# Two-layer trunk: sequence mixers and grouped sixteen-expert mixture-of-experts layers

A Trainium2 kernel in Tile, and a series of changes to it. Each change is traced through the code, then its result is given.

Each layer runs a mixer and then a mixture of 16 experts over 512 rows; an expert takes three weight chunks, two for the hidden halves and one for the way down. The chunks pass through a ring of nine: four in `rawA`, three in `moer`, one in `spare` and one as four quarter tiles of tag `sh` in `split`. TensorE multiplies, ScalarE and VectorE gate and evacuate, and GpSimd gathers rows and adds results into `self.acc` in DRAM; rows of an expert beyond 128 go through `more` and `overflow`. The eight PSUM banks are shared out by tag: two each of `acc`, `s` and `pt`, one each of `x` and `o`. Slot releases are tracked per tile, and `InOrder` adds issue-order edges for TensorE, ScalarE, VectorE and, in `out_second` and `Moe.run`, GpSimd.

## The inputs

The reference program's inputs, by name, type and shape:

~~~text
x: float32 [1, 512, 1024]
rel_bias: float32 [32, 8]
ln_g: float32 [2, 2, 1024]
ln_b: float32 [2, 2, 1024]
ab_w_in: float32 [1, 1024, 3592]
ab_gate_b: float32 [1, 8]
ab_conv: float32 [1, 4, 1024]
ab_head_norm: float32 [1, 512]
ab_w_out: float32 [1, 1024, 1024]
c_w_in: float32 [1, 1024, 2584]
c_gate_b: float32 [1, 24]
c_cmp_pos: float32 [1, 2, 32, 128]
c_cmp_w1: float32 [1, 2, 4096, 256]
c_cmp_w2: float32 [1, 2, 256, 128]
c_w_out: float32 [1, 1024, 1024]
moe_wr_g: float32 [2, 1024, 4]
moe_br_g: float32 [2, 4]
moe_wr_e: float32 [2, 4, 1024, 4]
moe_br_e: float32 [2, 4, 4]
moe_w_gate: float32 [2, 16, 1024, 512]
moe_w_up: float32 [2, 16, 1024, 512]
moe_w_down: float32 [2, 16, 512, 1024]
~~~

## The kernel

This version passes the check below. Parts that the changes do not touch are left out, as marked.

~~~python
import math
from contextlib import ExitStack
import concourse.bass as bass
import concourse.tile as tile
from concourse import mybir
from concourse._compat import with_exitstack
F32 = mybir.dt.float32
F32R = mybir.dt.float32r
BF16 = mybir.dt.bfloat16
I32 = mybir.dt.int32
AF = mybir.ActivationFunctionType
OP = mybir.AluOpType
AX = mybir.AxisListType
ORDERED = (mybir.EngineType.PE, mybir.EngineType.Activation, mybir.EngineType.DVE)
PSUM = bass.MemoryType.PSUM
DRAM = bass.MemoryType.DRAM
S, D, P = 512, 1024, 128
NB = S // P
KT = D // P
E, H = 16, 512
ALPHA = math.sqrt(2.0)
EPS = 1e-5
BIG = 1e30
NY = 640
OOB = 2048.0
POFF = [0, 128, 384, 768]
RING, RA, SPLITS = 9, 4, 4
def view(ap, offset, dims):
    return bass.AP(tensor=ap.tensor, offset=ap.offset + offset, ap=dims)
def mid(ap, n):
    return ap[:, None, :].to_broadcast([ap.shape[0], n, ap.shape[1]])
def last(ap, n):
    return ap.unsqueeze(len(ap.shape)).to_broadcast(list(ap.shape) + [n])
class Stream:
    def __init__(self, k):
        self.k = k
        self.chunks = []
        self.raw = {}
        self.parts = {}
    def add(self, aps):
        n = len(self.chunks)
        self.chunks += list(aps)
        return list(range(n, len(self.chunks)))
    def load(self, n, pool, queue=None, tag="raw"):
        if n >= len(self.chunks) or n in self.raw:
            return
        queue = queue or self.k.nc.sync
        if tag == "raw":
            t = pool.tile([P, 4096], F32, name="raw")
            self.raw[n] = [t[:, q * 1024:(q + 1) * 1024] for q in range(4)]
            for i in range(2):
                queue.dma_start(t[:, i * 2048:(i + 1) * 2048], self.chunks[n][:, i * 2048:(i + 1) * 2048])
        else:
            self.raw[n] = [pool.tile([P, 1024], F32, name=tag) for _ in range(4)]
            for q, t in enumerate(self.raw[n]):
                queue.dma_start(t, self.chunks[n][:, q * 1024:(q + 1) * 1024])
    def high(self, n, q, engine=None):
        k = self.k
        h = k.split.tile([P, 1024], F32R, name="sh")
# ... lines 60 to 65 left out
    def low(self, n, q, engine=None):
        h = self.parts[n, q][0]
        lo = self.k.split.tile([P, 1024], F32R, name="sl")
        self.parts[n, q] = (h, lo)
        r = self.raw[n][q]
        (engine or self.k.nc.vector).tensor_tensor(lo, r, h.bitcast(F32), op=OP.subtract)
    def split(self, n, q):
        if n < len(self.chunks) and (n, q) not in self.parts:
            self.high(n, q)
            self.low(n, q)
    def get(self, n, q):
        return self.parts[n, q]
class Kern:
    pass
def mm3(nc, out, lh, ll, rh, rl, start, stop):
    nc.tensor.matmul(out, lh, rh, start=start, stop=False)
    nc.tensor.matmul(out, lh, rl, start=False, stop=False)
    nc.tensor.matmul(out, ll, rh, start=False, stop=stop)
def rsqrt(k, v, n, tag):
    nc = k.nc
    y = k.small.tile([P, n], F32, name=tag + "y", bufs=2)
    nc.scalar.activation(y, v, AF.Sqrt, bias=k.eps)
    nc.vector.reciprocal(y, y)
    return y
def halves(t):
    return [t[:, w * 512:w * 512 + 512] for w in range(2)]
def ln_stats(k, x, st=None):
    nc = k.nc
    if st is None:
        st = k.small.tile([P, 2, 6], F32, name="lnst", bufs=2)
        for w in range(2):
            nc.vector.bn_stats(st[:, w], x[w])
    mv = k.small.tile([P, 2], F32, name="lnmv", bufs=2)
    nc.vector.bn_aggr(mv, st.rearrange("p a b -> p (a b)"))
    r = k.small.tile([P, 1], F32, name="lnr", bufs=2)
# ... lines 101 to 110 left out
def ln_scale(k, x, t, mv, r, shared=False):
# ... lines 112 to 115 left out
    b = k.small.tile([P, 1], F32, name="lnb", bufs=2)
    nc.vector.scalar_tensor_tensor(b, mv[:, 0:1], -1.0, r, op0=OP.mult, op1=OP.mult)
    for w in range(1 if shared else 2):
        nc.scalar.activation(t[:, w * 512:w * 512 + 512], x[w], AF.Identity, bias=b, scale=r)
def ln_affine(k, t, gb, shared=False):
    nc = k.nc
    c = [slice(w * 512, w * 512 + 512) for w in range(2)]
    for w in range(2):
        nc.vector.tensor_tensor(t[:, c[w]], t[:, c[w]], gb[:, 0, c[w]], op=OP.mult)
    for w in range(2):
        eng = nc.vector if shared and w else nc.gpsimd
        eng.tensor_tensor(t[:, c[w]], t[:, c[w]], gb[:, 1, c[w]], op=OP.add)
class InOrder:
    def __init__(self, k, engines=ORDERED):
        self.k = k
        self.before = {}
        self.engines = engines
    def __enter__(self):
        self.bb = self.k.nc.cur_bb
        self.start = len(self.bb.bb.instructions)
    def __exit__(self, *exc):
# ... lines 137 to 139 left out
        def follow(i, name):
            k.tc.add_manual_dep(i, name, info, reason="issue order")
# ... lines 142 to 150 left out
def bank(k, name):
    return k.ps.tile([P, 512], F32, name=name, bufs={"acc": 2, "s": 2, "pt": 2, "x": 1, "o": 1}[name])
def sbank(k):
    k.turn = (k.turn + 1) % 3
    return bank(k, "x" if k.turn == 2 else "s")
# ... lines 156 to 189 left out
def run(steps):
    for f in steps:
        f()
# ... lines 193 to 221 left out
def out_first(k, n, yh, yl, xsrc, xslot, tt):
    nc = k.nc
    x = {}
    def evac(tb, w, c, ps):
        j, u = divmod(tb, 2)
        if (u, w) == (0, 0):
            x[j] = xslot.tile([P, 2, D], F32, name="s")
            nc.gpsimd.dma_start(x[j], view(xsrc, j * 256 * D, [[D, P], [P * D, 2], [1, D]]))
            tt.append(k.s["de"[j]].tile([P, 2, D], F32, name="s"))
        nc.vector.scalar_tensor_tensor(tt[j][:, u, c], x[j][:, u, c], ALPHA, ps, op0=OP.mult, op1=OP.add)
    return out_blocks(k, n, yh, yl, evac)
def out_second(k, n, yh, yl, tt, which, moe):
    nc = k.nc
    gb = k.s["a"].tile([P, 2, D], F32, name="s")
# ... lines 236 to 238 left out
    def evac(tb, w, c, ps):
        nc.vector.tensor_tensor(rows[tb][:, c], rows[tb][:, c], ps, op=OP.add)
        if w == 0:
            st[tb] = k.small.tile([P, 2, 6], F32, name="lnst", bufs=2)
        nc.vector.bn_stats(st[tb][:, w], rows[tb][:, c])
# ... lines 244 to 270 left out
def small_proj(k, w, m, xh, xl):
    nc = k.nc
    t = k.p5.tile([P, 2, KT, m], F32R, name="p5")
# ... lines 274 to 280 left out
def softmax(k, Pt, i, sp, bias, mul=None):
# ... lines 282 to 284 left out
    st = k.small.tile([P, 2], F32, name="smx", bufs=8)
# ... lines 286 to 293 left out
def turned(k, Pt, kb):
# ... lines 295 to 299 left out
    pt = k.w2.tile([P, 512], F32, name="w2k")
# ... lines 301 to 323 left out
def raw_halves(k):
    t = k.rawA.tile([P, 2, 4, S], F32R, name="raw")
    return t[:, 0], t[:, 1]
def bias_tables(k, a):
    nc = k.nc
    t = k.s["d"].tile([32, 4, NY], F32, name="s")
    rb = k.small.tile([32, 8], F32, name="rb")
# ... lines 331 to 341 left out
def bias_tile(k, which, h):
    t = k.bt.tile([P, 512], F32, name="bt")
    k.nc.gpsimd.dma_start(t, view(k.rows[h], which * P * NY + P - 1, [[NY - 1, P], [1, 512]]))
    return t
def transposed(k, t, hi, lo=None, groups=(0, 1)):
    nc = k.nc
    n = t.shape[0]
    for g in groups:
        pp = k.ps.tile([P, 4, P], F32, name="pt", bufs=2)
# ... lines 351 to 355 left out
def mixer_ab(k, a, moe, prefetch):
# ... lines 357 to 359 left out
    def slot(n, shape=(P, 4, S), dtype=F32):
        return k.s[n].tile(list(shape), dtype, name="s")
    for n in ch[0:2]:
        t = k.rawA.tile([P, 4096], F32, name="raw")
# ... lines 364 to 368 left out
    def loadnext(i):
        if i < len(ch):
            st.load(ch[i], k.rawA)
    cw = small.tile([P, 8, 4], F32, name="convw")
    nc.gpsimd.dma_start(cw, a["convw"])
    wg = k.p5.tile([P, KT, 36], F32, name="p5")
# ... lines 375 to 377 left out
    gbias = small.tile([36, 1], F32, name="gbias")
    nc.gpsimd.dma_start(gbias[0:4], view(a["ab_gate_b"], 0, [[1, 4], [1, 1]]))
    nc.gpsimd.dma_start(gbias[32:36], view(a["ab_gate_b"], 4, [[1, 4], [1, 1]]))
    xs = [(k.xa.tile([P, 4, S], F32R, name="h"), k.xa.tile([P, 4, S], F32R, name="l")),
          raw_halves(k)]
    XH = [xs[kt // 4][0][:, kt % 4] for kt in range(KT)]
    XL = [xs[kt // 4][1][:, kt % 4] for kt in range(KT)]
    bqk = [slot("a"), slot("b")]
    cx = [k.ya.tile([P, 4, S], F32, name=n) for n in "hl"]
    def conv(c):
        def evac(eb, ps):
            x = cx[c][:, eb]
            nc.scalar.copy(x, ps)
            y = k.w2.tile([P, 512], F32, name="w2k")
# ... lines 392 to 396 left out
            th = k.w2.tile([P, 512], F32, name="w2k")
# ... lines 398 to 428 left out
    g4 = k.e8.tile([4, 4, S], F32, name="s")
    li, lf, t, M = (g4[:, j] for j in range(4))
    nc.scalar.activation(li, g[0:4], AF.Identity, bias=gbias[0:4])
    fz = k.w2.tile([36, S], F32, name="w2k")
# ... lines 433 to 450 left out
    pc = k.ps.tile([P, 2, NB, 4], F32, name="pt", bufs=2)
# ... lines 452 to 454 left out
    cols = small.tile([P, 2, NB, 4], F32, name="gcols")
    nc.vector.tensor_copy(cols, pc)
    bias_tables(k, a)
    hgb = k.w2.tile([P, 512], F32, name="w2k")
    nc.gpsimd.dma_start(hgb, view(a["ab_head_norm"], 0, [[0, P], [1, 512]]))
    og = slot("d")
    def ev_o(tb, ps):
        nc.scalar.activation(og[:, tb], ps, AF.Tanh, scale=0.5)
        nc.vector.scalar_tensor_tensor(og[:, tb], og[:, tb], 1.0, hgb, op0=OP.add, op1=OP.mult)
# ... lines 464 to 467 left out
    def mlstm_head(h):
        mb = bank(k, "o")
        nc.tensor.matmul(mb, k.ident[0:4, h:h + 1].to_broadcast([4, P]), M, start=True, stop=True)
        W = []
        for sb in range(NB):
# ... lines 473 to 476 left out
            w = k.w2.tile([P, 512], F32, name="w2k")
# ... lines 478 to 490 left out
    ya = (k.ya.tile([P, 4, S], F32R, name="h"), k.ya.tile([P, 4, S], F32R, name="l"))
    def mlstm_end():
        r = small.tile([P, 4, NB], F32, name="mr")
        mv = small.tile([P, 4, NB, 2], F32, name="mmv")
        bs = small.tile([P, 4, NB, 6], F32, name="mbs")
        v = small.tile([P, 4, NB], F32, name="mvv")
# ... lines 497 to 514 left out
    def mlstm_out(tb):
        pp = k.ps.tile([P, 4, P], F32, name="pt", bufs=2)
        for h in range(4):
            nc.tensor.transpose(pp[:, h], num[:, h, tb, 0:128], k.ident)
        c = slice(tb * P, (tb + 1) * P)
        nc.scalar.copy(ya[0][:, :, c], pp)
        nc.vector.tensor_tensor(ya[1][:, :, c], pp, ya[0][:, :, c].bitcast(F32), op=OP.subtract)
    for h in range(4):
        mlstm_head(h)
    aq = k.e8.tile([P, 4, S], F32, name="s")
# ... lines 525 to 538 left out
    class Unit:
        def __init__(self, h):
            self.h, self.hp, self.half = h, h // 2, slice(h % 2 * 64, h % 2 * 64 + 64)
        def scores(self, i):
            if i == NB - 1:
                self.bt = bias_tile(k, 0, self.h)
                self.Pt = k.p5.tile([P, 1280], F32, name="p5")
# ... lines 546 to 550 left out
        def turn(self, kb):
            return turned(k, self.Pt, kb) if kb < NB else None
# ... lines 553 to 560 left out
        def end(self):
            if self.h == 1:
                yx.extend(k.xa.tile([P, 4, S], F32R, name=n) for n in "hl")
# ... lines 564 to 572 left out
def mixer_c(k, a, xs, pre, vv, moe, prefetch):
# ... lines 574 to 576 left out
    XH = [xs[kt // 4][0][:, kt % 4] for kt in range(KT)]
    XL = [xs[kt // 4][1][:, kt % 4] for kt in range(KT)]
    def slot(n, shape=(P, 4, S), dtype=F32):
        return k.s[n].tile(list(shape), dtype, name="s")
    def loadnext(i):
        if i < len(ch):
            st.load(ch[i], k.rawA)
    wg = k.p5.tile([P, KT, 24], F32, name="p5")
    nc.gpsimd.dma_start(wg, a["cg"])
    gbias = small.tile([24, 1], F32, name="gbc")
    nc.gpsimd.dma_start(gbias, view(a["c_gate_b"], 0, [[1, 24], [1, 1]]))
    pos = small.tile([P, 2, 32], F32, name="cpos")
    nc.gpsimd.dma_start(pos, a["cpos"])
    w2 = k.w2.tile([P, 2, 2, P], F32, name="w2k")
    nc.gpsimd.dma_start(w2, a["cw2"])
    fold = small.tile([P, 64], F32, name="fold")
# ... lines 593 to 598 left out
    gs = k.w2.tile([24, S], F32, name="w2k")
    nc.scalar.activation(gs, g[:24], AF.Identity, bias=gbias)
    pg = k.ps.tile([P, NB, 24], F32, name="pt", bufs=2)
    for tb in range(NB):
        nc.tensor.transpose(pg[:, tb], gs[:, tb * P:(tb + 1) * P], k.ident[:24, :24])
    gates = small.tile([P, NB, 24], F32, name="gates")
# ... lines 605 to 608 left out
    for kv in range(2):
# ... lines 610 to 616 left out
        bb = [k.ya.tile([P, 16, P], F32R, name=n) for n in "hl"]
# ... lines 618 to 635 left out
        h2 = k.w2.tile([P, 256], F32, name="w2k")
        nc.scalar.copy(h2, ps[:, :256])
        pf = k.ps.tile([P, 2, 64], F32, name="pt", bufs=2)
        for hb in range(2):
            nc.tensor.matmul(pf[:, hb, :62], h2[:, hb * P:(hb + 1) * P], fold[:, :62], start=True, stop=True)
        u = k.w2.tile([P, 2, 62], F32, name="w2k")
        nc.scalar.copy(u, pf[:, :, :62])
        t = k.w2.tile([P, 2, 62], F32, name="w2k")
# ... lines 644 to 650 left out
        if kv == 0:
            for hb in range(2):
                nc.tensor.matmul(pc[:, :62], w2[:, 0, hb], u[:, hb], start=hb == 0, stop=hb == 1)
            kc = small.tile([P, 2, 31], F32, name="kcmp")
            nc.vector.tensor_copy(kc, pc[:, :62].rearrange("p (g n) -> p g n", g=2))
        else:
            vc = small.tile([31, 2, P], F32, name="vcmp")
# ... lines 658 to 666 left out
    qt = [slot("d"), k.e8.tile([P, 4, S], F32, name="s")]
# ... lines 668 to 671 left out
    ya = [k.ya.tile([P, 4, S], F32R, name=n) for n in "hl"]
# ... lines 673 to 676 left out
    class Unit:
        def __init__(self, h, br):
            self.h, self.br, self.g = h, br, h // 4
        def scores(self, i):
            h, br = self.h, self.br
            if i == NB - 1:
                self.Pt = k.p5.tile([P, 1280], F32, name="p5")
                if br == 0:
                    head["bt"] = bias_tile(k, 1, h)
                    head["pc"] = small.tile([P, NB, 32], F32, name="pc", bufs=1)
# ... lines 687 to 697 left out
            s2 = small.tile([P, 2], F32, name="smc", bufs=4)
# ... lines 699 to 707 left out
        def turn(self, kb):
            if kb < NB:
                return turned(k, self.Pt, kb)
            if self.br:
                return None
            pp = bank(k, "pt")
            for i in range(NB):
                nc.tensor.transpose(pp[:31, P * i:P * i + P], head["pc"][:, i, :31], k.ident)
            pt = k.w2.tile([P, 512], F32, name="w2k")
            nc.scalar.copy(pt[:31], pp[:31])
            return pt
        def times(self, kb, pt):
            if (self.br, kb) == (0, 0):
                head["o"] = bank(k, "o")
            o = head["o"]
            if kb < NB:
                c = 256 * self.br + self.g * P
                nc.tensor.matmul(o[:, P * kb:], vv[:, kb, c:c + P], pt[:, :512 - P * kb], start=(self.br, kb) == (0, 0),
                                 stop=(self.br, kb) == (1, NB - 1))
            elif self.br == 0:
                nc.tensor.matmul(o, vc[:, self.g], pt[:31], start=False, stop=False)
        def end(self):
            if self.br == 0:
                return
            if self.h == 4:
                yx.extend(k.xa.tile([P, 4, S], F32R, name=n) for n in "hl")
# ... lines 734 to 743 left out
class Moe:
    def __init__(self, k, a, layer):
        self.k, self.a, self.layer = k, a, layer
        nc = k.nc
        self.h = k.hmid[layer]
        self.acc = k.hacc[layer]
        self.last = 3 * E - 2 + layer
        self.wr = k.keep.tile([P, KT, 20], F32, name="wr")
        nc.gpsimd.dma_start(self.wr, a["wr"][layer])
        self.br = k.keep.tile([P, 20], F32, name="br")
        nc.gpsimd.dma_start(self.br, view(a["br"], layer * 20, [[0, P], [1, 20]]))
        self.lg = k.keep.tile([P, NB, 5, 4], F32, name="lg")
        self.pay = k.keep.tile([P, NB, 16, 4], F32R, name="rpay")
        for tb in range(NB):
            nc.gpsimd.tensor_copy(self.pay[:, tb, :, 0:2], k.tok[:, tb:tb + 1, None].to_broadcast([P, 16, 2]))
    def prepare(self):
        k, nc = self.k, self.k.nc
        gbt = k.small.tile([P, 2, KT], F32, name="gbt")
        nc.gpsimd.dma_start(gbt, self.a["gbt"][2 * self.layer])
        pb = bank(k, "o")
        for kt in range(KT):
            nc.tensor.matmul(pb[:, :20], gbt[:, 1, kt:kt + 1].to_broadcast([P, P]), self.wr[:, kt], start=kt == 0,
                             stop=kt == KT - 1)
        nc.vector.tensor_tensor(self.br, self.br, pb[:, :20], op=OP.add)
        nc.vector.tensor_tensor(self.wr, self.wr, last(gbt[:, 0], 20), op=OP.mult)
    def turn(self, tb, t):
        k = self.k
        if tb == 0:
            self.hT = k.s["b"].tile([P, 2, KT, P], F32, name="s")
        hT = self.hT[:, tb % 2]
        transposed(k, t, (hT[:, 0:4], hT[:, 4:8]))
    def logits(self, tb):
        k, nc = self.k, self.k.nc
        pl = bank(k, "ox"[tb % 2])
        for kt in range(KT):
            nc.tensor.matmul(pl[:, :20], self.hT[:, tb % 2, kt], self.wr[:, kt], start=kt == 0, stop=kt == KT - 1)
        nc.vector.tensor_tensor(self.lg[:, tb].rearrange("p a b -> p (a b)"), pl[:, :20], self.br, op=OP.add)
    def save(self, tb, t):
        self.k.nc.sync.dma_start(self.h[tb * P:(tb + 1) * P, :], t)
    def scaled(self, tb, t):
        k, nc = self.k, self.k.nc
        if tb % 2 == 0:
            self.ha = k.s["c"].tile([P, 2, D], F32, name="s")
        nc.scalar.activation(self.ha[:, tb % 2], t, AF.Copy, scale=ALPHA)
        nc.sync.dma_start(self.acc[tb * P:(tb + 1) * P, :], self.ha[:, tb % 2])
    def route(self):
        k, nc = self.k, self.k.nc
        sm = k.small
        beats = sm.tile([P, NB * 5, 16], BF16, name="beats")
# ... lines 793 to 801 left out
        rank = sm.tile([P, NB, 5, 4], F32, name="rank")
        nc.vector.tensor_reduce(rank.rearrange("p t g e -> p (t g) e"),
                                beats.rearrange("p a (i j) -> p a i j", i=4), axis=AX.X, op=OP.add)
        ohg = sm.tile([P, NB, 4], F32, name="ohg")
        nc.vector.tensor_scalar(ohg, rank[:, :, 0], 0.5, None, op0=OP.is_lt)
        A = sm.tile([P, NB, 16], BF16, name="ra")
        Ag = A.rearrange("p t (g e) -> p t g e", g=4)
        nc.vector.scalar_tensor_tensor(Ag, rank[:, :, 1:5], 1.5, last(ohg, 4), op0=OP.is_lt, op1=OP.mult)
        pp = k.ps.tile([P, 8, 16], F32, name="pt", bufs=2)
        for tb in range(NB):
            for u in range(tb):
                nc.tensor.matmul(pp[:, tb], k.ones, A[:, u], start=u == 0, stop=False)
            nc.tensor.matmul(pp[:, tb], k.before, A[:, tb], start=tb == 0, stop=True)
        for tb in range(NB):
            nc.tensor.matmul(pp[:, 4], k.ones, A[:, tb], start=tb == 0, stop=tb == NB - 1)
        self.pos = k.keep.tile([P, NB, 16], F32, name="rpos")
        nc.vector.tensor_tensor(self.pos, pp[:, 0:4], A, op=OP.mult)
        self.cnt = k.keep.tile([P, 16], I32, name="rcnt")
        flags = k.keep.tile([P, 4], I32, name="rfl")
        ox = self.ox.rearrange("p a b -> p (a b)")
        over = ox[:, 124:188].rearrange("p (a e) -> p a e", a=4)
        def later():
# ... lines 824 to 832 left out
            self.few = k.moe.tile([P, 2, E], F32, name="few", bufs=1)
# ... lines 834 to 841 left out
        def weights(ex):
            nc.scalar.activation(ex, ex, AF.Exp)
            self.wt = k.keep.tile([P, NB, 16], F32, name="rwt")
# ... lines 845 to 856 left out
    def one_hot(self, e, j, repeat):
        k, nc = self.k, self.k.nc
        oh = (k.split if j > 1 else k.early).tile([P, NB, P], F32R, name=("oh", "oho", "sl", "sl")[j],
                                                  bufs=None if j > 1 else 1)
        pos = last(self.pos[:, :, e], P)
        if repeat:
            iota = k.early.tile([P, P], BF16, name="sloto" if j else "slot", bufs=1)
            nc.vector.scalar_tensor_tensor(iota, self.less, self.few[:, j, e:e + 1], k.iota, op0=OP.mult, op1=OP.add)
        else:
            iota = k.iota
        if j == 0:
            nc.vector.tensor_tensor(oh, mid(iota, NB), pos, op=OP.is_equal)
        else:
            nc.vector.scalar_tensor_tensor(oh, pos, float(-j * P), mid(iota, NB), op0=OP.add, op1=OP.is_equal)
        return oh
    def collect(self, e, oh, pp, c, to=0):
        for tb in range(NB):
            self.k.nc.tensor.matmul(pp[:, c.start + to:c.stop + to], oh[:, tb], self.pay[:, tb, e, c], start=tb == 0,
                                    stop=tb == NB - 1)
    def slots(self, pp, tag="", weights=True, to=0):
        k, nc = self.k, self.k.nc
        wt, idx = (k.moe.tile([P, 1], t, name=n + tag, bufs=5) for n, t in (("wsl", F32), ("idx", I32)))
        nc.vector.tensor_scalar(idx, pp[:, to:to + 1], OOB, None, op0=OP.add)
        if weights:
            nc.vector.tensor_reduce(wt, pp[:, to + 2:to + 4], axis=AX.X, op=OP.add)
        return idx, wt
    def fetch(self, x, idx):
        self.k.nc.gpsimd.indirect_dma_start(out=x, out_offset=None, in_=self.h,
                                            in_offset=bass.IndirectOffsetOnAxis(ap=idx, axis=0),
                                            bounds_check=S - 1, oob_is_err=False)
    def scatter(self, y, idx):
        return self.k.nc.gpsimd.indirect_dma_start(
            out=self.acc, out_offset=bass.IndirectOffsetOnAxis(ap=idx, axis=0), in_=y, in_offset=None,
            bounds_check=S - 1, oob_is_err=False, compute_op=OP.add)
    def more_than(self, engine, i, e):
        if (engine, i, e) not in self.bit:
            self.bit[engine, i, e] = self.k.nc.snap((self.many[engine, i] >> e) & 1)
        return self.bit[engine, i, e] > 0
    def by_size(self, engine, e, f):
        most, half = (self.more_than(engine, i, e) for i in (1, 2))
        with self.k.tc.If(most) as c:
            f(1)
        with c.Else():
            with self.k.tc.If(half) as d:
                f(2)
            with d.Else():
                f(4)
# ... lines 904 to 915 left out
    def blocks(self, name):
        return bank(self.k, name).rearrange("p (a b) -> p a b", a=4)
    def turn_rows(self, x, name="pt"):
        px = [self.blocks(name) for _ in range(2)]
        for kt in range(KT):
            self.k.nc.tensor.transpose(px[kt // 4][:, kt % 4], x[:, kt * P:(kt + 1) * P], self.k.ident)
        return px
    def only_many(self, engine, e, many, few=None):
        with self.k.tc.If(self.more_than(engine, 1, e)) as c:
            many()
        if few:
            with c.Else():
                few()
    def keep_halves(self, e, x, px):
        nc = self.k.nc
        def high():
            for j in range(2):
                nc.scalar.copy(x[1][:, 4 * j:4 * j + 4], px[j])
        def low():
            for j in range(2):
                c = slice(4 * j, 4 * j + 4)
                nc.vector.tensor_tensor(x[2][:, c], px[j], x[1][:, c].bitcast(F32), op=OP.subtract)
        self.only_many(ORDERED[1], e, high, lambda: nc.scalar.copy(x[0][:, 0:4], px[0]))
        self.only_many(ORDERED[2], e, low, lambda: nc.vector.tensor_copy(x[0][:, 4:8], px[1]))
    def halve(self, e, chunk, blocks):
        k, nc = self.k, self.k.nc
        t = {kt: k.split.tile([P, 2, 512], F32R, name="sl") for kt in blocks}
        raw = {kt: chunk[kt // 2][:, kt % 2 * 512:kt % 2 * 512 + 512] for kt in blocks}
        def high():
            for kt in blocks:
                nc.scalar.copy(t[kt][:, 0], raw[kt])
        def low():
            for kt in blocks:
                nc.vector.tensor_tensor(t[kt][:, 1], raw[kt], t[kt][:, 0].bitcast(F32), op=OP.subtract)
# ... lines 950 to 952 left out
    def keep_rows(self, x, px):
        self.k.nc.scalar.copy(x[:, 0:4], px[0])
        self.k.nc.vector.tensor_copy(x[:, 4:8], px[1])
    def up(self, ps, x, chunk, n, blocks, t=None):
        m, wide = P // n, 512 // n
        if t and n == 1:
            for kt in blocks:
                mm3(self.k.nc, ps, x[1][:, kt], x[2][:, kt], t[kt][:, 0], t[kt][:, 1], kt == 0, kt == KT - 1)
            return
        if t:
            x = x[0]
        for kt in blocks:
            for i in range(n):
                c = kt % 2 * 512 + i * wide
                self.k.nc.tensor.matmul(ps[i * m:i * m + m, 0:wide], x[:, kt, 0:m], chunk[kt // 2][:, c:c + wide],
                                        start=kt == 0, stop=kt == KT - 1)
    def gate(self, s, ps, n):
        r, c = slice(0, P if n == 1 else P // 2), slice(0, 512 // max(n, 2))
        self.k.nc.scalar.activation(s[r, c], ps[r, c], AF.Silu)
    def hidden(self, s, ps, weight, n):
        r, c = slice(0, P if n == 1 else P // 2), slice(0, 512 // max(n, 2))
        u = ps[:, 256:512] if n == 1 else ps[P // 2:, c]
        self.k.nc.vector.scalar_tensor_tensor(s[r, c], s[r, c], weight[r], u, op0=OP.mult, op1=OP.mult)
    def turn_hidden(self, pp, s, n):
        r = P if n == 1 else P // 2
        for b in range(2):
            for i in range(P // r):
                c = b * P if n < 4 else 0
                self.k.nc.tensor.transpose(pp[:, b, i * r:i * r + r], s[0:r, c:c + P], self.k.ident[0:r, 0:r])
    def down(self, py, h, chunk, n, blocks):
        m = P // n
        wide = 1024 // max(n, 2)
        for q in blocks:
            x = h[:, q, 0:m] if n < 4 else h[:, q, q % 2 * m:q % 2 * m + m]
            for i in range(1024 // wide):
                out = py[i] if n == 1 else py[0][i * m:(i + 1) * m, 0:wide]
                self.k.nc.tensor.matmul(out, x, chunk[q][:, i * wide:(i + 1) * wide], start=q == 0, stop=q == 3)
    def results(self, y, py, n, half):
        nc = self.k.nc
        m = P // n
        for i in range(half * max(n, 2) // 2, (half + 1) * max(n, 2) // 2):
            wide = 1024 // max(n, 2)
            x = py[i] if n == 1 else py[0][i * m:(i + 1) * m, 0:wide]
            c = y[0:m, i * wide:(i + 1) * wide]
            if half:
                nc.vector.tensor_copy(c, x)
            else:
                nc.scalar.copy(c, x)
    def table(self):
        k, nc = self.k, self.k.nc
        self.less = k.moe.tile([P, P], BF16, name="less", bufs=1)
        nc.gpsimd.memset(self.less, 0.0)
        nc.gpsimd.memset(self.less[:, 32:64], -32.0)
    def fetch_beyond(self, e):
        pool = mybir.EngineType.Pool
        idx = self.got[e, 1][0]
        over = self.more_than(pool, 0, e)
        with self.k.tc.If(over):
            c = self.k.nc.values_load(self.cnt[0:1, e:e + 1], engines=(pool,), min_val=0, max_val=S)
            self.by_rest(c, lambda n: self.fetch(self.go[0:P // n], idx[0:P // n]))
    def by_rest(self, c, f):
        with self.k.tc.If(c > P + P // 2) as i:
# ... lines 1015 to 1020 left out
    def overflow(self, e, j, n):
        k, nc = self.k, self.k.nc
        ch = k.ch_moe[self.layer][3 * e:3 * e + 3]
        w = [k.stream.raw[c] for c in ch]
        idx, weight = self.got[e, j]
        self.keep_rows(self.ox, self.turn_rows(self.go))
        h = self.go[:, 512:1024].rearrange("p (a b) -> p a b", a=4)
        ps = [bank(k, "acc" if e else "s") for _ in range(2)]
        for f in range(2):
            self.up(ps[f], self.ox, w[f], n, range(KT))
        for f in range(2):
            s = self.go[:, f * 256:f * 256 + 256]
            self.gate(s, ps[f], n)
            self.hidden(s, ps[f], weight, n)
            pp = self.blocks("pt")
            self.turn_hidden(pp, s, n)
            nc.scalar.copy(h[:, 2 * f:2 * f + 2], pp[:, 0:2])
        py = [bank(k, "acc" if e else "s") for _ in range(2)]
        self.down(py, h, w[2], n, range(4))
        for half in range(2):
            self.results(self.go, py, n, half)
        self.scatter(self.go[0:P // n], idx[0:P // n])
    def more(self, e):
        k, nc = self.k, self.k.nc
        self.ox = k.split.tile([P, KT, P], F32, name="sl")
        v = nc.snap((self.flags >> e) & 1)
        with k.tc.If(v > 0):
            c = nc.values_load(self.cnt[0:1, e:e + 1], min_val=0, max_val=S)
            self.by_rest(c, lambda n: self.overflow(e, 1, n))
            def rest(j):
                with k.tc.If(c > j * P):
                    pp = bank(k, "pt")
                    self.collect(e, self.one_hot(e, j, False), pp, slice(0, 4))
                    self.got[e, j] = self.slots(pp, "p")
                    self.fetch(self.go, self.got[e, j][0])
                    self.overflow(e, j, 1)
                    if j < 3:
                        rest(j + 1)
            rest(2)
    def load(self, m, queue=None):
        k = self.k
        r = m % RING if m < self.last else RA
        pool, tag = ((k.rawA, "raw") if r < RA else (k.moer, "raw") if r < RING - 2 else
                     (k.spare, "raw") if r == RING - 2 else (k.split, "sh"))
        k.stream.load(k.ch_moe[self.layer][m], pool, queue, tag)
    def reload(self, m):
        if m + RING < self.last:
            self.load(m + RING)
        elif m % RING >= RA and self.last + m % RING - RA < 3 * E:
            self.load(self.last + m % RING - RA)
    def run(self, following, finish):
        k, nc, st = self.k, self.k.nc, self.k.stream
        ch = k.ch_moe[self.layer]
        pe, act, dve, pool = ORDERED + (mybir.EngineType.Pool,)
        self.go = k.moe.tile([P, D], F32, name="go", bufs=1)
        self.ox = k.moe.tile([P, 2, P], F32, name="hs", bufs=2)
        self.gx = [k.early.tile([P, D], F32, name=f"gx{i}", bufs=1) for i in range(2)]
        got, oh, x, px = {}, {}, {}, {}
        self.parts = {}
        self.got = got
        def turn(e):
            px[e] = self.turn_rows(self.gx[e % 2])
        def keep(e):
            x[e] = [k.early.tile([P, KT, P], F32R if i else F32, name=f"mx{i}", bufs=1) for i in range(3)]
            self.keep_halves(e, x[e], px[e])
        def find(e):
            pp = bank(k, "o")
            self.collect(e, oh[e], pp, slice(0, 4))
            self.collect(e, self.oho, pp, slice(0, 4), 4)
            got[e] = self.slots(pp)
            got[e, 1] = self.slots(pp, "o", to=4)
        def fetch(e):
            self.by_count(e, lambda r: self.fetch(self.gx[e % 2][r], got[e][0][r]))
        self.table()
        with k.order:
            later = self.route()
            for e in range(2):
                oh[e] = self.one_hot(e, 0, False)
                pp = bank(k, "ox"[e])
                self.collect(e, oh[e], pp, slice(0, 2))
                got[e] = self.slots(pp, weights=False)
                self.fetch(self.gx[e], got[e][0])
            for m in range(RING - 2, RING):
                self.load(m, nc.gpsimd)
            nc.gpsimd.memset(self.go, 0.0)
            weights = later()
            turn(0)
            keep(0)
            weights()
        self.order = InOrder(k, ORDERED + (pool,))
        with self.order:
            for e in range(E):
                self.expert(e, x[e], turn, keep, find, fetch, oh, following)
        y = self.y
        gb, emit = finish()
        with self.order:
            self.tail(self.t, y, self.accs, gb, emit)
    def expert(self, e, x, turn, keep, find, fetch, oh, following):
        k, nc, st = self.k, self.k.nc, self.k.stream
        pe, act, dve, pool = ORDERED + (mybir.EngineType.Pool,)
        final = e == E - 1
        w = [st.raw[c] for c in k.ch_moe[self.layer][3 * e:3 * e + 3]]
        y = self.y = k.moe.tile([P, D], F32, name="y", bufs=2)
        if final:
            nc.gpsimd.memset(y, 0.0)
        ps = [bank(k, "acc") for _ in range(2)]
        s = [k.moe.tile([P, 256], F32, name="hs", bufs=2) for _ in range(2)]
        h = k.moe.tile([P, 4, P], F32, name="hm", bufs=1)
        pp = {}
        def gate(f):
            self.by_size(act, e, lambda n: self.gate(s[f], ps[f], n))
            self.by_size(dve, e, lambda n: self.hidden(s[f], ps[f], weight, n))
        def split(f, j):
            m = e + f // 2
            if m < E:
                ch = st.raw[k.ch_moe[self.layer][3 * m + f % 2]]
                self.parts[m, f % 2, j] = self.halve(m, ch, range(4 * j, 4 * j + 4))
        def up(f, j):
            return lambda n: self.up(ps[f], x, w[f], n, range(4 * j, 4 * j + 4), self.parts[e, f, j])
        def lows(*parts):
            for f in following:
                for q in range(*parts):
                    st.low(f, q)
        def hot(n):
            oh[n] = self.one_hot(n, 0, True)
            self.oho = self.one_hot(n, 1, True)
        if 0 < e < E - 3:
            hot(e + 3)
        def first(n):
            if e == 0:
                if n == 0:
                    hot(0)
                find(n)
                if n < 3:
                    hot(n + 1)
                if n == 0:
                    self.fetch_beyond(0)
                if n == 2:
                    fetch(2)
        if e == 0:
            split(0, 0)
        self.by_size(pe, e, up(0, 0))
        split(0, 1)
        self.by_size(pe, e, up(0, 1))
        first(0)
        if e == 0:
            self.more(0)
            self.reload(0)
        split(1, 0)
        idx, weight = self.got[e]
        gate(0)
        self.by_size(pe, e, up(1, 0))
        split(1, 1)
        first(1)
        pp = self.blocks("x")
        self.by_size(pe, e, lambda n: (self.turn_hidden(pp, s[0], n), up(1, 1)(n)))
        nc.scalar.copy(h[:, 0:2], pp[:, 0:2])
        gate(1)
        if e:
            self.more(e)
            self.reload(3 * e)
        if final:
            for tb in range(NB):
                nc.sync.dma_start(self.accs[:, tb], self.acc[tb * P:(tb + 1) * P, :])
        else:
            self.fetch_beyond(e + 1)
        self.reload(3 * e + 1)
        if final:
            lows(0, 2)
        py = [bank(k, "s") for _ in range(2)]
        self.by_size(pe, e, lambda n: self.down(py, h, w[2], n, range(2)))
        first(2)
        pq = self.blocks("x")
        self.by_size(pe, e, lambda n: self.turn_hidden(pq, s[1], n))
        nc.vector.tensor_copy(h[:, 2:4], pq[:, 0:2])
        if final:
            lows(2, 4)
        if not final:
            turn(e + 1)
        split(2, 0)
        self.by_size(pe, e, lambda n: self.down(py, h, w[2], n, range(2, 4)))
        self.reload(3 * e + 2)
        if not final:
            keep(e + 1)
        self.by_size(act, e, lambda n: self.results(y, py, n, 0))
        self.by_size(dve, e, lambda n: self.results(y, py, n, 1))
        if e + 3 < E:
            first(3)
            if e:
                find(e + 3)
            fetch(e + 3)
        if not final:
            self.by_count(e, lambda r: self.scatter(y[r], idx[r]))
        if e == E - 2:
            self.accs = k.rawA.tile([P, NB, D], F32, name="raw")
            for f in following:
                st.load(f, k.rawA)
            self.t = k.rawA.tile([P, 4096], F32R, name="raw")
            pp = bank(k, "pt")
            for tb in range(NB):
                nc.tensor.transpose(pp[:, tb * P:tb * P + P], oh[E - 1][:, tb].bitcast(F32), k.ident)
            nc.scalar.copy(self.t[:, 2048:2560], pp)
            for f in following:
                for q in range(4):
                    st.high(f, q)
    def tail(self, t, y, acc, gb, emit):
        k, nc = self.k, self.k.nc
        e = E - 1
# ... lines 1229 to 1232 left out
        ps, stats, rows = {}, {}, {}
        alone = 0 if self.layer == 0 else NB - 1
        banks = (("s", "s"), ("x", "o")) + ((("s", "s"), ("x", "o")), (("acc", "acc"), ("pt", "pt")))[self.layer]
        by_pe = ((), (1, 2, 3))[self.layer]
        def back(tb):
            ps[tb] = [bank(k, n) for n in banks[tb]]
            for w in range(2):
                if tb in by_pe:
                    nc.tensor.matmul(ps[tb][w], k.ident, acc[:, tb, w * 512:w * 512 + 512], start=True, stop=False)
            def rows_back(r):
                for w in range(2):
                    for half in range(2):
                        c = half * 1024 + w * 512
                        nc.tensor.matmul(ps[tb][w], t[r, 2048 + tb * P:2048 + tb * P + P], t[r, c:c + 512],
                                         start=half == 0 and tb not in by_pe, stop=half == 1)
            self.by_size(ORDERED[0], e, lambda n: rows_back(slice(0, P // n)))
        def add(tb):
            rows[tb] = ps[tb] if tb in by_pe else halves(acc[:, tb])
            if tb not in by_pe:
                for w in range(2):
                    nc.vector.tensor_tensor(rows[tb][w], rows[tb][w], ps[tb][w], op=OP.add)
        def scale(tb):
            if tb != alone:
                ln_scale(k, rows[tb], acc[:, tb], *stats[tb])
        def affine(tb):
            if tb == alone:
                ln_alone(k, rows[tb], acc[:, tb], gb, *stats[tb])
            else:
                ln_affine(k, acc[:, tb], gb)
        def stats_(tb):
            stats[tb] = ln_stats(k, rows[tb])
        first, rest, products, end = emit
        soon = self.layer == 0
        back(0)
        back(1)
# ... lines 1268 to 1271 left out
        if soon:
            affine(0)
            first(0, acc[:, 0])
        add(1)
        for tb in range(1, NB + 2):
            if tb < NB:
                stats_(tb)
            if soon and 1 < tb <= NB:
                first(tb - 1, acc[:, tb - 1])
            if tb < NB:
                scale(tb)
                if not soon and tb + 2 < NB:
                    back(tb + 2)
                if tb + 1 < NB:
                    add(tb + 1)
            if not soon and tb <= NB:
                affine(tb - 1)
                first(tb - 1, acc[:, tb - 1])
            if tb > 1:
                end(tb - 2)
            if tb <= NB:
                rest(tb - 1)
                if soon and tb < NB:
                    affine(tb)
                products(tb - 1)
                if soon and tb + 2 < NB:
                    back(tb + 2)
@with_exitstack
def trunk(ctx, tc, a, out, upto=4):
# ... lines 1301 to 1313 left out
    dram = ctx.enter_context(tc.tile_pool(name="dram", bufs=1, space=DRAM))
    k.hmid = [dram.tile([S, D], F32, name=f"hmid{i}") for i in range(2)]
    k.hacc = [dram.tile([S, D], F32, name=f"hacc{i}") for i in range(2)]
    k.h1 = dram.tile([S, D], F32, name="h1")
    k.row = dram.tile([8, 2, NY], F32, name="row")
    k.rows = [dram.tile([2, P, NY], F32, name=f"rows{h}") for h in range(8)]
    const = ctx.enter_context(tc.tile_pool(name="const", bufs=1))
    k.keep = ctx.enter_context(tc.tile_pool(name="keep", bufs=1))
    k.split = ctx.enter_context(tc.tile_pool(name="split", bufs=SPLITS))
    k.rawA = ctx.enter_context(tc.tile_pool(name="rawA", bufs=RA))
    k.ps = ctx.enter_context(tc.tile_pool(name="ps", bufs=1, space=PSUM))
    def pool(stack, name, bufs=1, side="left"):
        return stack.enter_context(tc.tile_pool(name=name, bufs=bufs, side=side, reuse_waits="tile"))
# ... lines 1327 to 1334 left out
    def moe_raw(tag):
        k.right = ExitStack()
        k.moer = pool(k.right, "moer" + tag, RING - RA - 2, "right")
    def moe_pools(tag):
        k.left = ExitStack()
        k.small = pool(k.left, "smallm" + tag)
        k.moe = pool(k.left, "moe" + tag)
        k.spare = pool(k.left, "spare" + tag)
        k.early = pool(k.left, "early" + tag)
# ... lines 1344 to 1353 left out
    def close():
        k.left.close()
        k.right.close()
    mixer_pools("0")
    jp = k.w2.tile([P, P], I32, name="w2k")
    nc.gpsimd.iota(jp, pattern=[[1, P]], base=0, channel_multiplier=-1)
    k.ident = const.tile([P, P], F32, name="ident")
    nc.vector.tensor_scalar(k.ident, jp, 0.0, None, op0=OP.is_equal)
    k.before = const.tile([P, P], BF16, name="before")
    nc.vector.tensor_scalar(k.before, jp, 0.0, None, op0=OP.is_ge)
    k.ones = const.tile([P, P], BF16, name="ones")
    nc.vector.memset(k.ones, 1.0)
    k.eps = const.tile([P, 1], F32, name="eps")
    nc.vector.memset(k.eps, EPS)
    k.pow2 = const.tile([P, E], F32, name="pow2")
    for e in range(E):
        nc.gpsimd.memset(k.pow2[:, e:e + 1], 2.0 ** e)
    k.tok = const.tile([P, NB], F32, name="tok")
    nc.gpsimd.iota(k.tok, pattern=[[P, NB]], base=-2048, channel_multiplier=1, allow_small_or_imprecise_dtypes=True)
    k.iota = const.tile([P, P], BF16, name="iota")
    nc.gpsimd.iota(k.iota, pattern=[[1, P]], base=1, channel_multiplier=0, allow_small_or_imprecise_dtypes=True)
    k.rowmask = const.tile([P, 1], F32, name="rowmask")
# ... lines 1376 to 1383 left out
    def second_gb(layer, slot):
        t = slot.tile([P, 2, D], F32, name="s")
        nc.gpsimd.dma_start(t, view(k.gb, (2 * layer + 1) * 2 * D, [[0, P], [D, 2], [1, D]]))
        return t
    def write(tb, t):
        for w in range(2):
            c = slice(w * 512, w * 512 + 512)
            nc.sync.dma_start(out[tb * P:(tb + 1) * P, c], t[:, c])
    to_out = (write,) + (lambda tb: None,) * 3
    x = {}
    def to_mixer_c():
# ... lines 1395 to 1397 left out
        x["s"] = [tuple(k.xa.tile([P, 4, S], F32R, name=n) for n in "hl"), raw_halves(k)]
        XH, XL = ([x["s"][kt // 4][i][:, kt % 4] for kt in range(KT)] for i in range(2))
        vv = x["vv"] = k.s["b"].tile([P, NB, 512], F32, name="s")
        pp, ps = {}, {}
        def first(tb, t):
            nc.gpsimd.dma_start(k.h1[tb * P:(tb + 1) * P, :], t)
            c = slice(tb * P, (tb + 1) * P)
            for g in range(2):
                pp[g] = k.ps.tile([P, 4, P], F32, name="pt", bufs=2)
                for j in range(4):
                    nc.tensor.transpose(pp[g][:, j], t[:, (4 * g + j) * P:(4 * g + j + 1) * P], k.ident)
                nc.scalar.copy(x["s"][g][0][:, :, c], pp[g])
        def rest(tb):
            c = slice(tb * P, (tb + 1) * P)
            for h, lo in x["s"]:
                g = 0 if h is x["s"][0][0] else 1
                nc.vector.tensor_tensor(lo[:, :, c], pp[g], h[:, :, c].bitcast(F32), op=OP.subtract)
# ... lines 1415 to 1435 left out
        def fin():
            close()
            mixer_pools("1")
            return second_gb(0, k.s["c"]), to_out
# ... lines 1440 to 1451 left out
    def to_end():
        close()
        left = k.left = ExitStack()
        k.small = pool(left, "smalle")
        gb = second_gb(1, pool(left, "gbe"))
        return gb, to_out
# ... lines 1458 to 1478 left out
    def rows(w):
        return w.reshape(-1, P, w.shape[-1]).transpose(1, 0, 2)
# ... lines 1481 to 1516 left out
def kernel(**inputs):
# ... lines 1518 to 1523 left out
    a = {n: nc.dram_tensor(n, v.shape, _mybir.dt.from_np(v.dtype), kind="ExternalInput").ap()
         for n, v in arrays.items()}
    out = nc.dram_tensor("out", (S, D), F32, kind="ExternalOutput").ap()
# ... lines 1527 to 1531 left out
~~~

## The check

Each version is built for the chip and then run in the instruction-level simulator with its race detector on. The run must end, and the outputs must be finite and agree with the reference within bounds. A version can fail by a data race (a PSUM bank conflict among them), a semaphore race, a deadlock, NaN or inf, wrong values, a read of memory that it has not written, or a refusal by the build. The simulator fills memory that was never written with NaN and refuses most reads of bytes that still belong to an earlier tile. Tile gives a tile its slot at its first write; tiles of one tag take their slots in the order in which the code first writes them, while other ready work may be reordered; a deadlock over slots is found when the kernel is built.

## Change 1, to the kernel above

~~~diff
--- before.py
+++ after.py
@@ -25,6 +25,7 @@
 OOB = 2048.0
 POFF = [0, 128, 384, 768]
 RING, RA, SPLITS = 9, 4, 4
+LAST = 40
 def view(ap, offset, dims):
     return bass.AP(tensor=ap.tensor, offset=ap.offset + offset, ap=dims)
 def mid(ap, n):
@@ -747,7 +748,6 @@
         nc = k.nc
         self.h = k.hmid[layer]
         self.acc = k.hacc[layer]
-        self.last = 3 * E - 2 + layer
         self.wr = k.keep.tile([P, KT, 20], F32, name="wr")
         nc.gpsimd.dma_start(self.wr, a["wr"][layer])
         self.br = k.keep.tile([P, 20], F32, name="br")
@@ -1025,7 +1025,7 @@
         idx, weight = self.got[e, j]
         self.keep_rows(self.ox, self.turn_rows(self.go))
         h = self.go[:, 512:1024].rearrange("p (a b) -> p a b", a=4)
-        ps = [bank(k, "acc" if e else "s") for _ in range(2)]
+        ps = [bank(k, "acc") for _ in range(2)]
         for f in range(2):
             self.up(ps[f], self.ox, w[f], n, range(KT))
         for f in range(2):
@@ -1059,15 +1059,15 @@
             rest(2)
     def load(self, m, queue=None):
         k = self.k
-        r = m % RING if m < self.last else RA
+        r = m % RING if m < 3 * E - 3 else RA
         pool, tag = ((k.rawA, "raw") if r < RA else (k.moer, "raw") if r < RING - 2 else
                      (k.spare, "raw") if r == RING - 2 else (k.split, "sh"))
         k.stream.load(k.ch_moe[self.layer][m], pool, queue, tag)
     def reload(self, m):
-        if m + RING < self.last:
+        if m + RING < 3 * E - 3:
             self.load(m + RING)
-        elif m % RING >= RA and self.last + m % RING - RA < 3 * E:
-            self.load(self.last + m % RING - RA)
+        elif 0 <= m - LAST < 3:
+            self.load(3 * E - 3 + m - LAST)
     def run(self, following, finish):
         k, nc, st = self.k, self.k.nc, self.k.stream
         ch = k.ch_moe[self.layer]
@@ -1162,11 +1162,8 @@
         self.by_size(pe, e, up(0, 0))
         split(0, 1)
         self.by_size(pe, e, up(0, 1))
+        split(1, 0)
         first(0)
-        if e == 0:
-            self.more(0)
-            self.reload(0)
-        split(1, 0)
         idx, weight = self.got[e]
         gate(0)
         self.by_size(pe, e, up(1, 0))
@@ -1176,15 +1173,14 @@
         self.by_size(pe, e, lambda n: (self.turn_hidden(pp, s[0], n), up(1, 1)(n)))
         nc.scalar.copy(h[:, 0:2], pp[:, 0:2])
         gate(1)
-        if e:
-            self.more(e)
-            self.reload(3 * e)
+        self.more(e)
         if final:
             for tb in range(NB):
                 nc.sync.dma_start(self.accs[:, tb], self.acc[tb * P:(tb + 1) * P, :])
         else:
             self.fetch_beyond(e + 1)
-        self.reload(3 * e + 1)
+        for f in range(2):
+            self.reload(3 * e + f)
         if final:
             lows(0, 2)
         py = [bank(k, "s") for _ in range(2)]
~~~

The change runs `more(0)` at the later point every other expert uses, takes `overflow`'s `ps` from `acc` throughout, hoists `split(1, 0)` above `first(0)`, and reloads chunks 45 to 47 after chunks 40 to 42. Two things are to be checked: whether `overflow` finds both `acc` banks released by `gate(1)`, and whether chunks 45 to 47 enter `moer` slots only after the last reads of chunks 40 to 42.

Tag `acc` has two banks. `up(0, 0)` and `up(0, 1)` write `ps[0]`, `up(1, 0)` and `up(1, 1)` write `ps[1]`, and `gate(0)` and `gate(1)` hold their readers, `self.gate(s[f], ps[f], n)` and `self.hidden(s[f], ps[f], weight, n)`. `self.more(e)` stands below `gate(1)`, so both banks are released for the `ps` of `overflow`. Above expert 0 its `py` reuses them after the body's own `hidden`; for expert 0 it takes the two `s` banks, which the outer `py` first writes further down. `self.ox` finds an `sl` slot, since `up(1, 1)` has read the four tiles of `split(1, 1)`.

`moer` has 9 - 4 - 2 = 3 slots, and 40, 41 and 42 leave 4, 5 and 6 modulo 9. `reload(40)` follows `up(1, 1)` and `more(13)`; `reload(41)` follows `down` over `range(2, 4)`; `reload(42)` follows `up(0, 1)` and `more(14)`. Each of chunks 45, 46 and 47 is therefore loaded below every read of the chunk whose slot it takes, and 45 is there for `split(2, 0)` of expert 14.

Verdict: it passes the check.

Result: the version passed the check.

## Change 2, to the kernel above

~~~diff
--- before.py
+++ after.py
@@ -25,6 +25,7 @@
 OOB = 2048.0
 POFF = [0, 128, 384, 768]
 RING, RA, SPLITS = 9, 4, 4
+LAST = 40
 def view(ap, offset, dims):
     return bass.AP(tensor=ap.tensor, offset=ap.offset + offset, ap=dims)
 def mid(ap, n):
@@ -747,7 +748,6 @@
         nc = k.nc
         self.h = k.hmid[layer]
         self.acc = k.hacc[layer]
-        self.last = 3 * E - 2 + layer
         self.wr = k.keep.tile([P, KT, 20], F32, name="wr")
         nc.gpsimd.dma_start(self.wr, a["wr"][layer])
         self.br = k.keep.tile([P, 20], F32, name="br")
@@ -1059,15 +1059,15 @@
             rest(2)
     def load(self, m, queue=None):
         k = self.k
-        r = m % RING if m < self.last else RA
+        r = m % RING if m < 3 * E - 3 else RA
         pool, tag = ((k.rawA, "raw") if r < RA else (k.moer, "raw") if r < RING - 2 else
                      (k.spare, "raw") if r == RING - 2 else (k.split, "sh"))
         k.stream.load(k.ch_moe[self.layer][m], pool, queue, tag)
     def reload(self, m):
-        if m + RING < self.last:
+        if m + RING < 3 * E - 3:
             self.load(m + RING)
-        elif m % RING >= RA and self.last + m % RING - RA < 3 * E:
-            self.load(self.last + m % RING - RA)
+        elif 0 <= m - LAST < 3:
+            self.load(3 * E - 3 + m - LAST)
     def run(self, following, finish):
         k, nc, st = self.k, self.k.nc, self.k.stream
         ch = k.ch_moe[self.layer]
@@ -1162,12 +1162,12 @@
         self.by_size(pe, e, up(0, 0))
         split(0, 1)
         self.by_size(pe, e, up(0, 1))
+        split(1, 0)
         first(0)
+        idx, weight = self.got[e]
         if e == 0:
             self.more(0)
             self.reload(0)
-        split(1, 0)
-        idx, weight = self.got[e]
         gate(0)
         self.by_size(pe, e, up(1, 0))
         split(1, 1)
~~~

The change loads chunks 45 to 47 after chunks 40 to 42 under `LAST`, and moves `split(1, 0)` and the reading of `self.got[e]` ahead of `more(0)`. Two things are to be checked: whether chunks 45 to 47 find their `moer` slots released by chunks 40 to 42, and whether `self.ox` in `more(0)` can get an `sl` slot while the tiles of `split(1, 0)` await `up(1, 0)`.

`moer` has 9 - 4 - 2 = 3 slots, last filled from the ring by chunks 40, 41 and 42. `reload(40)` stands below `up(1, 1)` and `more(13)`, `reload(41)` below `down` over `range(2, 4)`, and `reload(42)` below `up(0, 1)` and `more(14)`. Those are the last reads of the three chunks, so 45, 46 and 47 find released slots. Reading `self.got[e]` early is also in order, as `first(0)` has just run `find(0)`.

`halve` makes one `sl` tile per entry of `blocks`, and `split(1, 0)` passes four entries; `SPLITS` is 4. Once `up(0, 1)` has read the tiles of `split(0, 1)`, those of `split(1, 0)` fill all four `sl` slots. Their reader on TensorE is `up(1, 0)`, which stands below `more(0)` and `gate(0)`.

`more(0)` takes `self.ox` from the same tag and first writes it in `keep_rows` inside the `If` block. The block needs at least one free slot of the four, and none is free. The slots wait for `up(1, 0)`, and `InOrder` holds `up(1, 0)` behind the block on TensorE. The circle is closed and the build deadlocks.

Verdict: it deadlocks.

Result: the version deadlocked.

~~~text
DeadlockException: Deadlock detected!
Tile rpay_17696 (needed by I-17697, InstTensorCopy from kernel.py::758) is waiting for a slot of tag 'rpay' (without tag= or offset=, a tile's tag is its name) of pool 'keep' (bufs=1); all of that tag's slots are held by rpay_160.
Tile raw_4506 (needed by I-4507, InstDMACopy from kernel.py::53) is waiting for a slot of tag 'raw' (without tag= or offset=, a tile's tag is its name) of pool 'moer0' (bufs=3); all of that tag's slots are held by raw_2156, raw_2159, raw_2162.
Tile raw_3332 (needed by I-3333, InstDMACopy from kernel.py::53) is waiting for a slot of tag 'raw' (without tag= or offset=, a tile's tag is its name) of pool 'rawA' (bufs=4); all of that tag's slots are held by raw_1785, raw_1788, raw_1791, raw_2153.
[cut]
~~~

## Change 3, on top of change 1

~~~diff
--- before.py
+++ after.py
@@ -25,7 +25,6 @@
 OOB = 2048.0
 POFF = [0, 128, 384, 768]
 RING, RA, SPLITS = 9, 4, 4
-LAST = 40
 def view(ap, offset, dims):
     return bass.AP(tensor=ap.tensor, offset=ap.offset + offset, ap=dims)
 def mid(ap, n):
@@ -748,6 +747,7 @@
         nc = k.nc
         self.h = k.hmid[layer]
         self.acc = k.hacc[layer]
+        self.last = 3 * E - 2 + layer
         self.wr = k.keep.tile([P, KT, 20], F32, name="wr")
         nc.gpsimd.dma_start(self.wr, a["wr"][layer])
         self.br = k.keep.tile([P, 20], F32, name="br")
@@ -1035,7 +1035,7 @@
             pp = self.blocks("pt")
             self.turn_hidden(pp, s, n)
             nc.scalar.copy(h[:, 2 * f:2 * f + 2], pp[:, 0:2])
-        py = [bank(k, "acc" if e else "s") for _ in range(2)]
+        py = [bank(k, "acc") for _ in range(2)]
         self.down(py, h, w[2], n, range(4))
         for half in range(2):
             self.results(self.go, py, n, half)
@@ -1064,10 +1064,10 @@
                      (k.spare, "raw") if r == RING - 2 else (k.split, "sh"))
         k.stream.load(k.ch_moe[self.layer][m], pool, queue, tag)
     def reload(self, m):
-        if m + RING < 3 * E - 3:
+        if m + RING < self.last:
             self.load(m + RING)
-        elif 0 <= m - LAST < 3:
-            self.load(3 * E - 3 + m - LAST)
+        elif m % RING >= RA and self.last + m % RING - RA < 3 * E:
+            self.load(self.last + m % RING - RA)
     def run(self, following, finish):
         k, nc, st = self.k, self.k.nc, self.k.stream
         ch = k.ch_moe[self.layer]
@@ -1162,8 +1162,11 @@
         self.by_size(pe, e, up(0, 0))
         split(0, 1)
         self.by_size(pe, e, up(0, 1))
+        first(0)
+        if e == 0:
+            self.more(0)
+            self.reload(0)
         split(1, 0)
-        first(0)
         idx, weight = self.got[e]
         gate(0)
         self.by_size(pe, e, up(1, 0))
@@ -1174,10 +1177,7 @@
         nc.scalar.copy(h[:, 0:2], pp[:, 0:2])
         gate(1)
         self.more(e)
-        if final:
-            for tb in range(NB):
-                nc.sync.dma_start(self.accs[:, tb], self.acc[tb * P:(tb + 1) * P, :])
-        else:
+        if not final:
             self.fetch_beyond(e + 1)
         for f in range(2):
             self.reload(3 * e + f)
~~~

The change restores `self.last` in `reload` and the early `more(0)`, keeps the later `self.more(e)`, takes `py` in `overflow` from `acc`, and drops the DMA into `self.accs`. Two things are to be checked: whether `self.accs` is written before `tail` reads it, and whether the early `more(0)` can get two `acc` banks while `ps[0]` awaits `gate(0)`.

The version it starts from fills `self.accs` with `nc.sync.dma_start(self.accs[:, tb], self.acc[tb * P:(tb + 1) * P, :])` in the final expert. The diff removes that loop and puts no other copy in its place, while `add` in `tail` still reads `halves(acc[:, tb])`. That is a fault, but one that shows only when the program runs; slots are settled when it is built. The same holds for the doubled `more(0)`, which would feed the results left in `self.go` through `overflow` again.

At the early `more(0)`, `up(0, 1)` has finished `ps[0]`, which holds one of two `acc` banks. In `overflow` both `ps` tiles now come from `acc`, and so do both `py` tiles. `self.up(ps[f], self.ox, w[f], n, range(KT))` writes `ps[0]` and `ps[1]` before the body's first `gate`, so the block needs two banks and one is free.

The outer `ps[0]` is released by `gate(0)`, which stands below the block and which `InOrder` keeps behind it on ScalarE and VectorE. Block, bank and `gate(0)` wait in a ring, so the build deadlocks.

Verdict: it deadlocks.

Result: the version deadlocked.

~~~text
DeadlockException: Deadlock detected!
Tile rpay_18123 (needed by I-18124, InstTensorCopy from kernel.py::758) is waiting for a slot of tag 'rpay' (without tag= or offset=, a tile's tag is its name) of pool 'keep' (bufs=1); all of that tag's slots are held by rpay_160.
Tile raw_4937 (needed by I-4938, InstDMACopy from kernel.py::52) is waiting for a slot of tag 'raw' (without tag= or offset=, a tile's tag is its name) of pool 'moer0' (bufs=3); all of that tag's slots are held by raw_2156, raw_2159, raw_2162.
Tile raw_3318 (needed by I-3319, InstDMACopy from kernel.py::52) is waiting for a slot of tag 'raw' (without tag= or offset=, a tile's tag is its name) of pool 'rawA' (bufs=4); all of that tag's slots are held by raw_1785, raw_1788, raw_1791, raw_2153.
[cut]
~~~

## Change 4, to the kernel above

~~~diff
--- before.py
+++ after.py
@@ -1176,15 +1176,11 @@
         self.by_size(pe, e, lambda n: (self.turn_hidden(pp, s[0], n), up(1, 1)(n)))
         nc.scalar.copy(h[:, 0:2], pp[:, 0:2])
         gate(1)
-        if e:
-            self.more(e)
-            self.reload(3 * e)
-        if final:
-            for tb in range(NB):
-                nc.sync.dma_start(self.accs[:, tb], self.acc[tb * P:(tb + 1) * P, :])
-        else:
+        self.more(e)
+        if not final:
             self.fetch_beyond(e + 1)
-        self.reload(3 * e + 1)
+        for f in range(2):
+            self.reload(3 * e + f)
         if final:
             lows(0, 2)
         py = [bank(k, "s") for _ in range(2)]
~~~

The change calls `self.more(e)` after `gate(1)` for every expert, gathers two `reload` calls into a loop, and removes the final expert's DMA from `self.acc` into `self.accs`. Two things are to be checked: whether expert 0's overflow rows are added to `self.acc` exactly once, given the earlier `more(0)`, and whether `self.accs` holds the accumulated rows when `tail` reads it.

In expert 0 the early `self.more(0)` below `first(0)` stays, and `self.more(e)` below `gate(1)` now runs too. `fetch_beyond(0)` fills `self.go` once, and `overflow` ends by writing its results over `self.go` and scattering them. If expert 0 has its flag set, the second `overflow` takes those results as input rows and adds a second, wrong product at the same indices. This fault depends on the routing and shows only when outputs are compared. The second `reload(0)` is harmless: `load` returns when `n in self.raw`.

`self.accs` is a `rawA` tile, and the deleted loop was the copy of `self.acc` into it; the diff adds none. `tail` receives it as `acc`. In layer 0 `by_pe` is empty, so `add` sets `rows[tb]` to `halves(acc[:, tb])` and runs `tensor_tensor(rows[tb][w], rows[tb][w], ps[tb][w], op=OP.add)`.

That instruction is both a write and a read of the tile. It reads bytes still belonging to a weight chunk that `Stream.load` put in the slot. The simulator refuses the read before any output is compared; a chip would add weights to the rows.

Verdict: it reads memory that it has not written, or goes out of bounds.

Result: the version read memory that it had not written, or went out of bounds.

~~~text
RuntimeError: Attempt to read data for sbuf tensor raw_16957 (id: 943) accessed memory that's potentially conflicting with
  - raw_13229 (line 49, id: 784)
~~~
